# Head normalisation and dilated-group merging moved out of the output-projection staging into side generators that run beside the last projections

A Trainium2 kernel in Tile, reviewed for correctness before it was run.

## The reference

~~~python
import math
import jax
import jax.numpy as jnp
from jax import lax
import numpy as np
D_MODEL = 1024
BATCH = 1
SEQ = 1024
DEPTH = 1
HEAD_DIM = 64
A_HEADS = D_MODEL // 4 // HEAD_DIM
A_QK_DIM = HEAD_DIM // 2
B_HEADS = D_MODEL // 2 // HEAD_DIM
C_HEADS = D_MODEL // 4 // HEAD_DIM
C_PAIRS = ((128, 1), (512, 4), (2048, 16))
C_GROUPS = len(C_PAIRS)
A_W = A_HEADS * HEAD_DIM
B_W = B_HEADS * HEAD_DIM
C_W = C_HEADS * HEAD_DIM
MIX_W = A_W + B_W + C_W
A_OFF = 0
B_OFF = A_OFF + 3 * A_W
F_OFF = B_OFF + 3 * B_W
C_OFF = F_OFF + B_HEADS
N_IN = C_OFF + 3 * C_GROUPS * C_W
D_FF = 4 * D_MODEL
N_BUCKETS = 32
MAX_DISTANCE = 2048
N_BIAS_HEADS = A_HEADS + C_GROUPS * C_HEADS
Q_BLOCK = 128
NORM_EPS = 1e-6
NEG_INF = -1e30
kernel_name = "hybrid_diff_fox_dilated_trunk"
def rmsnorm(x, g):
    xf = x.astype(jnp.float32)
    y = xf * lax.rsqrt(jnp.mean(xf * xf, axis=-1, keepdims=True) + NORM_EPS)
    return (y * g.astype(jnp.float32)).astype(x.dtype)
def t5_bucket(dist):
    max_exact = N_BUCKETS // 2
    d = jnp.maximum(dist, 0)
    df = jnp.maximum(d, 1).astype(jnp.float32)
    large = max_exact + (jnp.log(df / max_exact) / math.log(MAX_DISTANCE / max_exact)
                         * (N_BUCKETS - max_exact)).astype(jnp.int32)
    large = jnp.minimum(large, N_BUCKETS - 1)
    return jnp.where(d < max_exact, d, large)
def diff_attention(q, k, v, lam, lam_init, sub_g, bias_a):
    bsz, seq = q.shape[0], q.shape[1]
    scale = A_QK_DIM ** -0.5
    kpos = jnp.arange(seq)
    def block(i):
        q0 = i * Q_BLOCK
        qb = lax.dynamic_slice_in_dim(q, q0, Q_BLOCK, axis=1)
        dist = (q0 + jnp.arange(Q_BLOCK))[:, None] - kpos[None, :]
        bias = jnp.transpose(bias_a[t5_bucket(dist)], (2, 0, 1)).astype(jnp.float32)
        logits = jnp.einsum('bqhcd,bkhcd->bchqk', qb, k).astype(jnp.float32) * scale + bias
        logits = jnp.where(dist >= 0, logits, NEG_INF)
        p = jax.nn.softmax(logits, axis=-1)
        a = p[:, 0] - lam * p[:, 1]
        return jnp.einsum('bhqk,bkhd->bqhd', a.astype(v.dtype), v)
    out = lax.map(block, jnp.arange(seq // Q_BLOCK))
    out = jnp.moveaxis(out, 0, 1).reshape(bsz, seq, A_HEADS, HEAD_DIM)
    return rmsnorm(out, sub_g) * (1.0 - lam_init)
def forgetting_attention(q, k, v, f_logit):
    bsz, seq = q.shape[0], q.shape[1]
    scale = HEAD_DIM ** -0.5
    log_f = jax.nn.log_sigmoid(f_logit.astype(jnp.float32))
    cum = jnp.transpose(jnp.cumsum(log_f, axis=1), (0, 2, 1))
    kpos = jnp.arange(seq)
    def block(i):
        q0 = i * Q_BLOCK
        qb = lax.dynamic_slice_in_dim(q, q0, Q_BLOCK, axis=1)
        cq = lax.dynamic_slice_in_dim(cum, q0, Q_BLOCK, axis=2)
        causal = (q0 + jnp.arange(Q_BLOCK))[:, None] >= kpos[None, :]
        decay = cq[:, :, :, None] - cum[:, :, None, :]
        logits = jnp.einsum('bqhd,bkhd->bhqk', qb, k).astype(jnp.float32) * scale + decay
        logits = jnp.where(causal, logits, NEG_INF)
        p = jax.nn.softmax(logits, axis=-1)
        return jnp.einsum('bhqk,bkhd->bqhd', p.astype(v.dtype), v)
    out = lax.map(block, jnp.arange(seq // Q_BLOCK))
    return jnp.moveaxis(out, 0, 1).reshape(bsz, seq, B_HEADS, HEAD_DIM)
def dilated_attention(q, k, v, bias_c):
    bsz, seq = q.shape[0], q.shape[1]
    scale = HEAD_DIM ** -0.5
    qs = [q[:, :, g] for g in range(C_GROUPS)]
    ks = [k[:, :, g] for g in range(C_GROUPS)]
    vs = [v[:, :, g] for g in range(C_GROUPS)]
    def block(i):
        q0 = i * Q_BLOCK
        qpos = q0 + jnp.arange(Q_BLOCK)
        outs, lses = [], []
        for g, (window, dil) in enumerate(C_PAIRS):
            n_keys = window // dil + 1
            dist = jnp.arange(n_keys) * dil
            kidx = qpos[:, None] - dist[None, :]
            valid = kidx >= 0
            kidx = jnp.maximum(kidx, 0)
            kg = jnp.take(ks[g], kidx, axis=1)
            vg = jnp.take(vs[g], kidx, axis=1)
            qg = lax.dynamic_slice_in_dim(qs[g], q0, Q_BLOCK, axis=1)
            bias = bias_c[t5_bucket(dist), g * C_HEADS:(g + 1) * C_HEADS]
            logits = (jnp.einsum('bqhd,bqkhd->bhqk', qg, kg).astype(jnp.float32) * scale
                      + jnp.transpose(bias).astype(jnp.float32)[None, :, None, :])
            logits = jnp.where(valid[None, None], logits, NEG_INF)
            m = jnp.max(logits, axis=-1, keepdims=True)
            e = jnp.exp(logits - m)
            s = jnp.sum(e, axis=-1, keepdims=True)
            outs.append(jnp.einsum('bhqk,bqkhd->bqhd', (e / s).astype(vg.dtype), vg))
            lses.append((m + jnp.log(s))[..., 0])
        alpha = jax.nn.softmax(jnp.stack(lses, axis=0), axis=0)
        alpha = jnp.transpose(alpha, (0, 1, 3, 2))[..., None]
        return jnp.sum(alpha * jnp.stack(outs, axis=0).astype(jnp.float32), axis=0)
    out = lax.map(block, jnp.arange(seq // Q_BLOCK))
    return jnp.moveaxis(out, 0, 1).reshape(bsz, seq, C_HEADS, HEAD_DIM).astype(q.dtype)
def setup_inputs(seed: int = 0) -> dict:
    key = jax.random.key(seed)
    ks = jax.random.split(key, 16)
    L, D = DEPTH, D_MODEL
    def nrm(k, shape, s):
        return jax.random.normal(k, shape, jnp.float32) * s
    return {
        'x': nrm(ks[0], (BATCH, SEQ, D), 1.0),
        'norm1_g': 1.0 + nrm(ks[1], (L, D), 0.02),
        'w_in': nrm(ks[2], (L, D, N_IN), D ** -0.5),
        'b_f': 2.0 + nrm(ks[3], (L, B_HEADS), 0.1),
        'lam_q1': nrm(ks[4], (L, A_QK_DIM), 0.1),
        'lam_k1': nrm(ks[5], (L, A_QK_DIM), 0.1),
        'lam_q2': nrm(ks[6], (L, A_QK_DIM), 0.1),
        'lam_k2': nrm(ks[7], (L, A_QK_DIM), 0.1),
        'diff_norm_g': 1.0 + nrm(ks[8], (L, HEAD_DIM), 0.02),
        'w_o': nrm(ks[9], (L, MIX_W, D), MIX_W ** -0.5),
        'norm2_g': 1.0 + nrm(ks[10], (L, D), 0.02),
        'w_1': nrm(ks[11], (L, D, D_FF), D ** -0.5),
        'w_2': nrm(ks[12], (L, D_FF, D), D_FF ** -0.5),
        'rel_bias': nrm(ks[13], (N_BUCKETS, N_BIAS_HEADS), 0.5),
        'final_g': 1.0 + nrm(ks[14], (D,), 0.02),
    }
def reference(x, norm1_g, w_in, b_f, lam_q1, lam_k1, lam_q2, lam_k2, diff_norm_g,
              w_o, norm2_g, w_1, w_2, rel_bias, final_g):
    bsz, seq = x.shape[0], x.shape[1]
    bias_a = rel_bias[:, :A_HEADS]
    bias_c = rel_bias[:, A_HEADS:]
    for l in range(DEPTH):
        h = rmsnorm(x, norm1_g[l])
        proj = jnp.einsum('bsd,dn->bsn', h, w_in[l])
        qa = proj[..., A_OFF:A_OFF + A_W].reshape(bsz, seq, A_HEADS, 2, A_QK_DIM)
        ka = proj[..., A_OFF + A_W:A_OFF + 2 * A_W].reshape(bsz, seq, A_HEADS, 2, A_QK_DIM)
        va = proj[..., A_OFF + 2 * A_W:B_OFF].reshape(bsz, seq, A_HEADS, HEAD_DIM)
        lam_init = 0.8 - 0.6 * math.exp(-0.3 * l)
        lam = (jnp.exp(jnp.sum(lam_q1[l].astype(jnp.float32) * lam_k1[l].astype(jnp.float32)))
               - jnp.exp(jnp.sum(lam_q2[l].astype(jnp.float32) * lam_k2[l].astype(jnp.float32)))
               + lam_init)
        out_a = diff_attention(qa, ka, va, lam, lam_init, diff_norm_g[l], bias_a)
        qb = proj[..., B_OFF:B_OFF + B_W].reshape(bsz, seq, B_HEADS, HEAD_DIM)
        kb = proj[..., B_OFF + B_W:B_OFF + 2 * B_W].reshape(bsz, seq, B_HEADS, HEAD_DIM)
        vb = proj[..., B_OFF + 2 * B_W:F_OFF].reshape(bsz, seq, B_HEADS, HEAD_DIM)
        f_logit = proj[..., F_OFF:C_OFF] + b_f[l]
        out_b = forgetting_attention(qb, kb, vb, f_logit)
        qc = proj[..., C_OFF:C_OFF + C_GROUPS * C_W].reshape(bsz, seq, C_GROUPS, C_HEADS, HEAD_DIM)
        kc = proj[..., C_OFF + C_GROUPS * C_W:C_OFF + 2 * C_GROUPS * C_W].reshape(bsz, seq, C_GROUPS, C_HEADS, HEAD_DIM)
        vc = proj[..., C_OFF + 2 * C_GROUPS * C_W:N_IN].reshape(bsz, seq, C_GROUPS, C_HEADS, HEAD_DIM)
        out_c = dilated_attention(qc, kc, vc, bias_c)
        mixed = jnp.concatenate([out_a.reshape(bsz, seq, A_W).astype(x.dtype),
                                 out_b.reshape(bsz, seq, B_W).astype(x.dtype),
                                 out_c.reshape(bsz, seq, C_W).astype(x.dtype)], axis=-1)
        x = x + jnp.einsum('bsm,md->bsd', mixed, w_o[l])
        h2 = rmsnorm(x, norm2_g[l])
        u = jnp.square(jax.nn.relu(jnp.einsum('bsd,df->bsf', h2, w_1[l])))
        x = x + jnp.einsum('bsf,fd->bsd', u, w_2[l])
    return rmsnorm(x, final_g)
_drawn_inputs = setup_inputs
def setup_inputs(seed=0):
    import zlib
    import numpy as np
    out = dict(_drawn_inputs(seed))
    spreads = {}
    factors = {'norm1_g': 3.124,
     'b_f': 2.948,
     'lam_q1': 2.78,
     'lam_k1': 3.419,
     'lam_q2': 6.747,
     'lam_k2': 6.459,
     'diff_norm_g': 7.68,
     'norm2_g': 3.423,
     'final_g': 2.9}
    for name, (base, spread) in spreads.items():
        noise = np.random.default_rng([zlib.crc32(name.encode()), seed]).standard_normal(out[name].shape)
        drawn = base * np.exp(spread * noise) if base else spread * noise
        out[name] = jnp.asarray(drawn.astype(out[name].dtype))
    for name, factor in factors.items():
        out[name] = (out[name] * factor).astype(out[name].dtype)
    return out
~~~

## The kernel before

This version passed the check below.

Parts that the change does not touch are left out, as marked.

~~~python
import math
from contextlib import ExitStack
import numpy as np
import concourse.bass as bass
import concourse.tile as tile
from concourse import bass_utils, mybir
from concourse._compat import with_exitstack
F32 = mybir.dt.float32
F32R = mybir.dt.float32r
AF = mybir.ActivationFunctionType
ALU = mybir.AluOpType
PSUM = bass.MemoryType.PSUM
DRAM = bass.MemoryType.DRAM
P = 128
S = 1024
DM = 1024
DFF = 4096
NB = 8
NEG = -1e30
EPS = 1e-6
BIG = 3e38
ORDER = "C00 C01 A00 C10 A01 C11 A02 C20 A03 B02 C21 B03 B00 B01"
PACE = {"C00": 1.0, "C01": 0.78, "A00": 0.239, "C10": 0.75, "A01": 0.552, "C11": 0.829, "A02": 0.243, "C20": 1.15, "A03": 0.116, "C21": 0.224, "B02": 0.69, "B03": 0.373, "B00": 0.474, "B01": 0.917}
BUBBLE = 4.12
AHEAD = 2
BT = 3
TURNS = {"A": 30, "B": 1, "C": 1}
LAG = 2
STEP = {"s": 0.8, "t": 1.8, "o": 0.7}
A_OFF = 0
B_OFF = 768
F_OFF = 2304
C_OFF = 2312
DILS = (1, 4, 16)
VA = 1151
VC = 383
VG3 = 127
VOFF = (VA, VA + VC, VA + 2 * VC)
VL = VA + 2 * VC + VG3
# ... lines 40 to 45 left out
def _onehot():
# ... lines 47 to 58 left out
    return oh
def dap(ap, offset, dims):
    return bass.AP(tensor=ap.tensor, offset=ap.offset + offset, ap=dims)
@with_exitstack
def trunk_kernel(ctx, tc, x, norm1_g, w_in, b_f, lam_q1, lam_k1, lam_q2, lam_k2,
                 diff_norm_g, w_o, norm2_g, w_1, w_2, rel_bias, final_g, onehot, out):
    nc = tc.nc
    V, G, A, T = nc.vector, nc.gpsimd, nc.scalar, nc.tensor
# ... lines 67 to 70 left out
    def pool(name, bufs, space=None):
        kw = {} if space is None else dict(space=space)
        return ctx.enter_context(tc.tile_pool(name=name, bufs=bufs, **kw))
# ... lines 74 to 88 left out
    def htile(shape, dt, name):
        return hp.tile(shape, dt, tag="h", name=name)
    def utile(shape, dt, name):
        return up.tile(shape, dt, tag="u", name=name)
    def ptile(shape, dt, name):
        return pp.tile(shape, dt, tag="p", name=name)
    def qtile(shape, dt, name):
        return qp.tile(shape, dt, tag="q", name=name)
    def wtile(shape, dt, name):
        return wp.tile(shape, dt, tag="w", name=name)
    def rtile(shape, name):
        return rp.tile(shape, F32, tag="r", name=name)
    def vtile(shape, dt, name):
        return vp.tile(shape, dt, tag="v", name=name)
    def ttile(shape, name):
        return tp.tile(shape, F32, tag="t", name=name)
    def stile(shape, name, bufs=None):
        kw = {} if bufs is None else dict(bufs=bufs)
        return sp.tile(shape, F32, tag=name, name=name, **kw)
    state = {}
    warm = const.tile([P, 1], F32, name="warm")
    G.memset(warm, 1.0)
    A.activation(warm, warm, AF.Sqrt)
    ident = const.tile([P, P], F32, name="ident")
# ... lines 113 to 115 left out
    ident_r = const.tile([P, P], F32R, name="ident_r")
# ... lines 117 to 121 left out
    above_r = const.tile([P, P], F32R, name="above_r")
    V.tensor_copy(above_r, above)
    def newton_rsqrt(y, t, w, eng):
        eng.tensor_tensor(w, y, y, op=ALU.mult)
        eng.tensor_tensor(w, w, t, op=ALU.mult)
        eng.tensor_scalar(w, w, -0.5, 1.5, op0=ALU.mult, op1=ALU.add)
        eng.tensor_tensor(y, y, w, op=ALU.mult)
    def row_rstd(src, junk):
        ss = stile([P, 1], "ss", 3)
        A.activation(junk, src, AF.Square, accum_out=ss)
        return rstd(ss)
    def rstd(ss):
        t = stile([P, 1], "nt", 3)
        V.tensor_scalar(t, ss, 1.0 / DM, EPS, op0=ALU.mult, op1=ALU.add)
        y = stile([P, 1], "ny", 3)
        w = stile([P, 1], "nw", 3)
        A.activation(w, t, AF.Sqrt)
        V.reciprocal(y, w)
        newton_rsqrt(y, t, w, V)
        return y
    def bcast_row(vec, n, name):
        t = ttile([P, n], name)
        dma(t, dap(vec, 0, [[0, P], [1, n]]))
        return t
    def norm_transpose(sb, src, g_bc, dst, name):
        xh = ptile([P, DM], F32, name)
        y = row_rstd(src, xh)
        V.scalar_tensor_tensor(xh, src, y, g_bc, op0=ALU.mult, op1=ALU.mult)
        half, c0 = sb // 4, (sb % 4) * P
        for q in range(2):
            pt = ps_t.tile([P, 512], F32, tag="t", name="pt")
# ... lines 153 to 161 left out
    def split_tiles(name):
        return [[[htile([P, 2, 512], F32R, f"{name}{l}{h}{k}") for k in range(4)]
                 for h in range(2)] for l in range(2)]
    hT = split_tiles("hT")
    rep = [None] * 4
    def bias_vectors():
        rb = const.tile([33, 16], F32, name="rb")
        G.memset(rb[32:33, :], NEG)
        dma(rb[0:32, :], rel_bias)
        vec_d = dp.tile([16, VL], F32, name="vec_d")
        for c in range(2):
# ... lines 173 to 176 left out
            for c2 in range(0, n, 512):
                n2 = min(512, n - c2)
                pv = ps_o.tile([P, 512], F32, tag="o", name="pv")
                T.matmul(pv[:16, :n2], rb, oh[:, c2:c2 + n2], start=True, stop=True)
                V.tensor_copy(vs[:, c2:c2 + n2], pv[:16, :n2])
            dma(vec_d[:, 1024 * c:1024 * c + n], vs[:, :n])
        yield
        for r in (1, 0, 2, 3):
            off, n, r0, rows = ((0, VA, 0, P), (VOFF[0], VC, 4, P), (VOFF[1], VC, 8, P),
                                (VOFF[2], VG3, 12, 64))[r]
            t = dp.tile([rows, 4, n], F32, name=f"rep{r0}")
            dma(t[:, :, :], dap(vec_d[:, :], r0 * VL + off, [[0, rows], [VL, 4], [1, n]]))
            rep[r] = t
            yield
    def toeplitz(dst, r, h, n, rows, width):
        a = rep[r][:, :, :]
        dma(dst, dap(a, h * n + rows - 1, [[4 * n - 1, rows], [1, width]]))
    lam_init = 0.8 - 0.6 * math.exp(-0.3 * 0)
    dg2 = const.tile([P, 1], F32, name="dg2")
    nlam = const.tile([P, 1], F32, name="nlam")
    bf_bc = const.tile([P, 8], F32, name="bf_bc")
    def small_operands():
        lams = ttile([P, 6, 32], "lams")
        for i, v in enumerate((lam_q1, lam_k1, lam_q2, lam_k2)):
            dma(lams[:, i, :], dap(v, 0, [[0, P], [1, 32]]))
        for hh in range(2):
            dma(dg2[hh * 64:(hh + 1) * 64, :], dap(diff_norm_g, 0, [[1, 64], [1, 1]]))
        dma(bf_bc, dap(b_f, 0, [[0, P], [1, 8]]))
        V.tensor_scalar(dg2, dg2, 1.0 - lam_init, None, op0=ALU.mult)
        ldot = const.tile([P, 2], F32, name="ldot")
        for i in range(2):
            V.tensor_tensor_reduce(out=lams[:, 4 + i, :], in0=lams[:, 2 * i, :], in1=lams[:, 2 * i + 1, :],
                                   scale=1.0, scalar=0.0, op0=ALU.mult, op1=ALU.add,
                                   accum_out=ldot[:, i:i + 1])
        lexp = const.tile([P, 2], F32, name="lexp")
        A.activation(lexp, ldot, AF.Exp)
        V.tensor_tensor(nlam, lexp[:, 0:1], lexp[:, 1:2], op=ALU.subtract)
        V.tensor_scalar(nlam, nlam, lam_init, -1.0, op0=ALU.add, op1=ALU.mult)
    mix_d = dp.tile([768, S], F32, name="mix_d")
    def load_split(src_rows, shape, name, alloc=wtile):
        raw = rtile(shape, "raw")
        dma(raw, src_rows)
        wh = alloc(shape, F32R, name + "h")
        wl = alloc(shape, F32R, name + "l")
        A.activation(wh, raw, AF.Copy)
        G.tensor_tensor(wl, raw, wh.bitcast(F32), op=ALU.subtract)
        return wh, wl
    def proj_T(cols, between=None):
        ws = [load_split(w_in[:, c0:c0 + P].rearrange("(k p) n -> p k n", p=P), [P, 8, P], "wq")
              for c0, _ in cols]
        for half in range(2):
            for (wh, wl), (_, evac) in zip(ws, cols):
                ps = ps_d.tile([P, 512], F32, tag="d", name="psd")
                for k in range(8):
                    hh = hT[0][half][k // 2][:, k % 2, :]
                    hl = hT[1][half][k // 2][:, k % 2, :]
                    T.matmul(ps, wh[:, k, :], hh, start=(k == 0), stop=False)
                    T.matmul(ps, wh[:, k, :], hl, start=False, stop=False)
                    T.matmul(ps, wl[:, k, :], hh, start=False, stop=(k == 7))
                    if k == 7:
                        evac(ps, half)
                    yield 0.65
            if half == 0 and between is not None:
                between()
    def v_weights(c0, nv, alloc=wtile):
        return [load_split(w_in[kh * 512:(kh + 1) * 512, c0:c0 + nv].rearrange("(k p) n -> p k n", p=P),
                           [P, 4, nv], "wv", alloc) for kh in range(2)]
    def v_block(ws, vt, sb, nf=0, f_out=None, box={}):
# ... lines 245 to 247 left out
        if sb % 4 == 0:
            for p in range(2):
                vt[p].append(vtile([P, 4, 256], F32R, "vt"))
        if sb % per == 0:
            box["ps"] = ps_d.tile([P, 512], F32, tag="d", name="psd")
# ... lines 253 to 263 left out
        if sb % per == per - 1:
# ... lines 265 to 272 left out
            if nf:
                V.tensor_tensor(f_out[:, sb, :], ps[:, 256:264], bf_bc, op=ALU.add)
        yield 0.65
    def proj_v(c0, nf=0, f_out=None):
        ws = v_weights(c0, 256 + nf)
        vt, box = [[], []], {}
        for sb in range(NB):
            yield from v_block(ws, vt, sb, nf, f_out, box)
        return vt
    def proj_A(c0, scale, dst):
        hi = utile([P, S], F32R, "ahi")
        lo = utile([P, S], F32R, "alo")
        def evac(ps, half):
            cs = slice(half * 512, (half + 1) * 512)
            A.activation(hi[:, cs], ps, AF.Copy, scale=scale)
            V.scalar_tensor_tensor(lo[:, cs], ps, scale, hi[:, cs].bitcast(F32),
                                   op0=ALU.mult, op1=ALU.subtract)
        yield from proj_T([(c0, evac)])
        dma(dst[:, 0, :], hi.bitcast(F32))
        dma(dst[:, 1, :], lo.bitcast(F32))
    def stack_A(src, u, keys):
        st = utile([P, S], F32R, "sa")
        base = 64 * u * S
        for r in range(2):
            dims = [[2 * S, 32], [0, 2], [1, S]] if keys else [[S, 64], [1, S]]
            dma(st[64 * r:64 * r + 64, :].bitcast(F32), dap(src, base + (r * S if keys else 0), dims))
        return st
    def permuted(ps_rows, dst_rows, half, dil):
# ... lines 301 to 306 left out
    def stack_q(dil):
        qs = [utile([P, S], F32R, "qs") for _ in range(2)]
        def evac(ps, half):
            for hh in range(2):
                own, oth = slice(hh * 64, hh * 64 + 64), slice(64 - hh * 64, 128 - hh * 64)
                i, o = permuted(ps[own, :], qs[hh][own, :], half, dil)
                A.activation(o, i, AF.Copy, scale=0.125)
                i, o2 = permuted(ps[own, :], qs[hh][oth, :], half, dil)
                V.scalar_tensor_tensor(o2, i, 0.125, o.bitcast(F32), op0=ALU.mult, op1=ALU.subtract)
        return qs, evac
    def stack_k(dil):
        kh, kl = [], []
        for hh in range(2):
            kh.append(utile([P, S], F32R, "kh"))
            kl.append(utile([P, S], F32R, "kl"))
            G.memset(kl[hh][64 - hh * 64:128 - hh * 64, :].bitcast(F32), 0.0)
        def evac(ps, half):
            for hh in range(2):
                own = slice(hh * 64, hh * 64 + 64)
                i, o = permuted(ps[own, :], kh[hh][own, :], half, dil)
                A.activation(o, i, AF.Copy)
                i, o2 = permuted(ps[own, :], kl[hh][own, :], half, dil)
                V.tensor_tensor(o2, i, o.bitcast(F32), op=ALU.subtract)
        return kh, kl, evac
    def project_qk(cq, ck, dil, between=None):
        qs, evac_q = stack_q(dil)
        if between is None:
            yield from proj_T([(cq, evac_q)])
        kh, kl, evac_k = stack_k(dil)
        if between is None:
            yield from proj_T([(ck, evac_k)])
        else:
            yield from proj_T([(cq, evac_q), (ck, evac_k)], between)
        for hh, t in enumerate(kh):
            own, oth = slice(hh * 64, hh * 64 + 64), slice(64 - hh * 64, 128 - hh * 64)
# ... lines 342 to 345 left out
    def transposed(blocks):
        n = P * len(blocks)
        pt = ps_t.tile([P, 512], F32, tag="t", name="pt")
# ... lines 349 to 357 left out
    def out_sum(po, n, dst, view=lambda a: a):
        u = stile([64, 256], "u", 2)
        A.activation(u[:, :n], po[64:128, :n], AF.Copy)
        V.tensor_tensor(dst, view(po[0:64, :n]), view(u[:, :n]), op=ALU.add)
    def pv_block(po, cols, vt, kb, h, pT, c0, n, first, last):
        lhs = vt[kb // 4][:, kb % 4, h * P:(h + 1) * P]
        for part in range(2):
            T.matmul(po[:, cols:cols + n], lhs, pT[part][:, c0:c0 + n],
                     start=(first and part == 0), stop=(last and part == 1))
    def causal_pv(ip, rows, vt, h, dst):
        po = ps_o.tile([P, 512], F32, tag="o", name="po")
# ... lines 369 to 388 left out
    def softmax_row(pt, mats, table, wq, acc, total, mask=False):
        for ch in range((wq + 511) // 512):
            n = min(512, wq - 512 * ch)
            s = ps_s.tile([P, 512], F32, tag="s", name="s")
# ... lines 393 to 406 left out
    def store_rows(st, n, dsts):
        pst = ps_t.tile([P, 512], F32, tag="t", name="pt")
# ... lines 409 to 414 left out
    sa_d = dp.tile([4, S], F32, name="sa_d")
    aqk_d = dp.tile([2, 2, P, 2, S], F32, name="aqk_d")
# ... lines 417 to 423 left out
    def table_A(h):
        t = tables["A", 0, h] = ttile([P, S], "tab")
        toeplitz(t, 0, h, VA, P, S)
    def attend_A(h, qk, vt):
        qs, ks = qk
        p, hh = h // 2, h % 2
        box = {}
        def before(ip):
# ... lines 432 to 454 left out
            return rows
        def after(ip, rows):
            orow = box["oa"][hh * 64:(hh + 1) * 64, :]
            yield from causal_pv(ip, rows, vt[p], hh, orow[:, ip * 256:(ip + 1) * 256])
# ... lines 459 to 465 left out
    oc_d = dp.tile([3, 2, P, S], F32, name="oc_d")
    st_d = dp.tile([3, 2, 4, S], F32, name="st_d")
    co_d = dp.tile([3, 4, S], F32, name="co_d")
# ... lines 469 to 471 left out
    def store_vC(g, vn, half):
        for p in range(2):
            if half == 0:
                vc_d[g, p] = dp.tile([S, 256], F32, name=f"v_d{g}{p}")
# ... lines 476 to 508 left out
    def attend_C(g, p, qk, vt):
# ... lines 510 to 527 left out
        def before(hh, ip):
            if hh == 0 and ip == 0:
                setup()
            if g < 2:
                pt = qtile([P, 2, 256], F32, "prow")
                s = ps_s.tile([P, 512], F32, tag="s", name="s")
# ... lines 534 to 542 left out
            else:
                pt = qtile([P, 4, P], F32, "prow")
                s = ps_s.tile([P, 512], F32, tag="s", name="s")
# ... lines 546 to 551 left out
        def after(hh, ip, pt):
            orow = box["oc"][hh * 64:(hh + 1) * 64, :]
            if g < 2:
# ... lines 555 to 561 left out
                po = ps_o.tile([P, 512], F32, tag="o", name="po")
# ... lines 563 to 571 left out
            else:
                pT = transposed([pt[:, j, :] for j in range(4)])
                yield "t"
                po = ps_o.tile([P, 512], F32, tag="o", name="po")
# ... lines 576 to 593 left out
    def coefs_C():
# ... lines 595 to 598 left out
        for g in range(3):
            for t, tile_ in ((0, cm), (1, cs)):
# ... lines 601 to 607 left out
                for h in range(4):
                    dma(d[8 * h:8 * h + 8, :].rearrange("p (r j) -> p r j", r=dl),
                        dap(st_d[g, t, h:h + 1, :], 0, [[nj, 8], [S // dl, dl], [1, nj]]))
                nat[t][g] = d.rearrange("p (r j) -> p j r", r=dl)
        def view(g, a):
# ... lines 613 to 616 left out
        for g in range(3):
            e = ce[:, g, :]
            V.tensor_tensor(view(g, e), nat[0][g], view(g, nmin), op=ALU.subtract)
            A.activation(e, e, AF.Exp, scale=-1.0)
            if g == 0:
                V.tensor_tensor(view(g, tot), view(g, e), nat[1][g], op=ALU.mult)
            else:
                V.tensor_tensor(view(g, tmp), view(g, e), nat[1][g], op=ALU.mult)
                V.tensor_tensor(tot, tot, tmp, op=ALU.add)
        V.reciprocal(tmp, tot)
        for g in range(3):
            V.tensor_tensor(ce[:, g, :], ce[:, g, :], tmp, op=ALU.mult)
            dma(co_d[g].rearrange("h (q n) -> (h q) n", n=P), ce[:, g, :])
    rb_d = dp.tile([8, S], F32, name="rb_d")
    ncum_d = dp.tile([8, S], F32, name="ncum_d")
    def decay_B(fl):
        f = fl.rearrange("p b h -> p (b h)")
        lx = qtile([P, 512], F32, "lx")
        t = [lx[:, 64 * i:64 * (i + 1)] for i in range(4)]
        V.scalar_tensor_tensor(t[0], f, -1.0, f, op0=ALU.mult, op1=ALU.max)
        A.activation(t[0], t[0], AF.Exp, scale=-1.0)
        V.tensor_scalar(t[1], t[0], 1.0, None, op0=ALU.add)
        V.tensor_scalar(t[2], t[1], -1.0, None, op0=ALU.add)
        V.tensor_tensor(t[2], t[0], t[2], op=ALU.subtract)
        V.reciprocal(t[3], t[1])
        V.tensor_tensor(t[2], t[2], t[3], op=ALU.mult)
        A.activation(t[1], t[1], AF.Ln)
        V.tensor_tensor(t[1], t[1], t[2], op=ALU.add)
        V.scalar_tensor_tensor(t[0], f, 0.0, t[1], op0=ALU.min, op1=ALU.subtract)
        lf = t[0].rearrange("p (b h) -> p b h", h=8)
        pre = t[3].rearrange("p (b h) -> p b h", h=8)
        V.memset(pre[:, 0, :], 0.0)
        for b in range(1, NB):
            V.tensor_tensor(pre[:, b, :], pre[:, b - 1, :], lf[:, b - 1, :], op=ALU.add)
        tri = lx[:, 256:512].rearrange("p (t q) -> p t q", t=2)
        G.memset(tri, 1.0)
        G.affine_select(out=tri[:, 0, :], in_=tri[:, 0, :], pattern=[[1, P]], compare_op=ALU.is_ge,
                        fill=0.0, base=0, channel_multiplier=-1)
        pc = ps_o.tile([P, 512], F32, tag="o", name="po")
        T.matmul(pc[:, :64], tri[:, 0, :], t[0], start=True, stop=False)
        T.matmul(pc[:, :64], tri[:, 1, :], t[3], start=False, stop=True)
        V.tensor_copy(t[1], pc[:, :64])
        pt = ps_t.tile([P, 512], F32, tag="t", name="pt")
        T.transpose(pt[:64, :P], t[1], ident)
        nr = qtile([64, P], F32, "nr")
        A.activation(nr, pt[:64, :P], AF.Copy, scale=-1.0)
        dma(dap(ncum_d[:, :], 0, [[P, NB], [S, 8], [1, P]]), nr)
    def project_B(p, between=None):
        return project_qk(B_OFF + p * P, B_OFF + 512 + p * P, 1, between)
    def table_B(h):
        t = tables["B", h] = ttile([P, S], "nck")
        dma(t, dap(ncum_d[:, :], h * S, [[0, P], [1, S]]))
    def decay_table(h, ip):
        nck = tables["B", h]
        wd, c0 = (2 * ip + 2) * P, 2 * ip * P
        dec = ttile([P, S], "dec")
        ref = stile([P, 1], "ref", 3)
        V.tensor_scalar(ref, nck[:, c0:c0 + 1], -1.0, None, op0=ALU.mult)
        G.tensor_scalar(dec[:, :wd], nck[:, :wd], ref, 1.0, op0=ALU.add, op1=ALU.mult)
        return dec
    def attend_B(p, qk, vt):
        qs, kh, kl = qk
        box = {}
        def before(hh, ip):
            h = 2 * p + hh
            if ip == 0:
                if hh == 0:
                    box["ob"] = ttile([P, S], "ob")
                    box["st"] = stile([P, 2, NB], "stb", 2)
                    box["dec"] = decay_table(h, 0)
            rows = []
            dec = box["dec"]
            if (hh, ip) == (0, 2):
                table_B(h + 1)
            for qi in (2 * ip, 2 * ip + 1):
                wq = (qi + 1) * P
                acc = stile([P, 2], "accb", 6)
                pt = prow(wq)
                yield from softmax_row(pt, qk_mats(qs, kh, kl, hh, slice(qi * P, (qi + 1) * P)),
                                       dec, wq, acc, box["st"][:, hh, qi:qi + 1], mask=True)
                rows.append(pt)
                if qi % 2 == 0 and (hh, ip) != (1, 3):
                    box["dec"] = decay_table(h + ip // 3, (ip + 1) % 4)
            return rows
        def after(hh, ip, rows):
            h, ob = 2 * p + hh, box["ob"]
            orow = ob[hh * 64:(hh + 1) * 64, :]
            yield from causal_pv(ip, rows, vt[p % 2], hh, orow[:, ip * 256:(ip + 1) * 256])
            if ip == 3:
                dma(mix_d[256 + h * 64:256 + (h + 1) * 64, :], orow)
            if ip == 3 and hh == 1:
                st = box["st"].rearrange("p h b -> p (h b)")
                V.reciprocal(st, st)
                store_rows(st, 16, [rb_d[2 * p:2 * p + 2].rearrange("h (b q) -> (h b) q", q=P)])
        for hh in range(2):
            for ip in range(4):
                yield ((lambda hh=hh, ip=ip: before(hh, ip)),
                       (lambda rows, hh=hh, ip=ip: after(hh, ip, rows)))
    def bcast_heads(src, first, cs):
        t = htile([P, 2, 512], F32, "hb")
        for hh in range(2):
            dma(t[hh * 64:(hh + 1) * 64], dap(src, (first + hh) * S + cs.start,
                                              [[0, 64], [2 * S, 2], [1, 512]]))
        return t
    def raw_mixed(src, cs, name):
        t = htile([P, 2, 512], F32, name)
        dma(t, src[:, cs].rearrange("(m p) s -> p m s", p=P))
        return t
    def mixed_A(cs):
        o = raw_mixed(mix_d[0:256], cs, "oa")
        t = bcast_heads(sa_d[:, :], 0, cs)
        w = htile([P, 2, 512], F32, "naw")
        yield
        G.tensor_tensor(w, o, o, op=ALU.mult)
        yield
        for m in range(2):
            pm = ps_d.tile([P, 512], F32, tag="d", name="psd")
            T.matmul(pm, state["half_ones"], w[:, m, :], start=True, stop=True)
            V.tensor_tensor(t[:, m, :], t[:, m, :], pm, op=ALU.add)
        y = htile([P, 2, 512], F32, "nay")
        A.activation(y, t, AF.Ln)
        A.activation(y, y, AF.Exp, scale=-0.5)
        yield
        newton_rsqrt(y, t, w, V)
        V.scalar_tensor_tensor(o, o, dg2, y, op0=ALU.mult, op1=ALU.mult)
        return o
    def mixed_B(mp, cs):
        o = raw_mixed(mix_d[256 * mp:256 * (mp + 1)], cs, "ob")
        r = bcast_heads(rb_d[:, :], 4 * (mp - 1), cs)
        yield
        G.tensor_tensor(o, o, r, op=ALU.mult)
        return o
    def mixed_C(cs):
        os_, cb = [], []
        for g in range(3):
            os_.append(htile([P, 2, 512], F32, "oc"))
            dma(os_[g], oc_d[g][:, :, cs].rearrange("m p s -> p m s"))
            cb.append(bcast_heads(co_d[g], 0, cs))
        yield
        for g, (o, c) in enumerate(zip(os_, cb)):
            for m in range(2):
                V.tensor_tensor(o[:, m, :], o[:, m, :], c[:, m, :], op=ALU.mult)
                if g:
                    V.tensor_tensor(os_[0][:, m, :], os_[0][:, m, :], o[:, m, :], op=ALU.add)
        return os_[0]
    def mixed(mp, half):
        cs = slice(half * 512, (half + 1) * 512)
        o = yield from mixed_A(cs) if mp == 0 else mixed_C(cs) if mp == 3 else mixed_B(mp, cs)
        yield
        hi = htile([P, 2, 512], F32R, "mxh")
        lo = htile([P, 2, 512], F32R, "mxl")
        A.activation(hi, o, AF.Copy)
        V.tensor_tensor(lo, o, hi.bitcast(F32), op=ALU.subtract)
        return hi, lo
    def wo_tiles(mp, alloc):
        return [load_split(w_o[m * P:(m + 1) * P, :], [P, DM], "wo", alloc)
                for m in (2 * mp, 2 * mp + 1)]
    x1, xa = [], []
    def out_proj(sb, mx, wo, src, dst):
        s0 = (sb % 4) * P
        for dh in range(2):
            cs = slice(dh * 512, (dh + 1) * 512)
            ps = ps_d.tile([P, 512], F32, tag="d", name="psd")
            for i, (wh, wl) in enumerate(wo):
                hi, lo = mx[0][:, i, s0:s0 + P], mx[1][:, i, s0:s0 + P]
                T.matmul(ps, hi, wh[:, cs], start=(i == 0), stop=False)
                T.matmul(ps, hi, wl[:, cs], start=False, stop=False)
                T.matmul(ps, lo, wh[:, cs], start=False, stop=(i == 1))
                if i == 0:
                    yield 0.65
            V.tensor_tensor(dst[:, cs], src[:, cs], ps, op=ALU.add)
            yield 0.65
    mx, staged = {}, {}
    def advance(mp, half):
        gen = staged.setdefault((mp, half), mixed(mp, half))
        try:
            next(gen)
        except StopIteration as e:
            mx[mp, half] = e.value
    def first_part():
        advance(3, 0)
    def out_proj_parts():
        needs = {0: [u for u in sched if u[0] == "A"] + [sched[-2]],
                 2: [("B", 0, 2), ("B", 0, 3)], 1: sched}
        parts = (3, 0, 2, 1)
        steps = {(3, 1): [(3, 1)], (0, 0): [(0, 1)], (0, 1): [(0, 1)], (0, 2): [(0, 1)], (0, 3): [(0, 1)]}
        steps.update({(3, sb): [(0, 0)] for sb in range(2, 7)})
        steps[3, 7] = [(0, 1)]
        for mp, nxt, sb in ((0, 2, 4), (2, 1, AHEAD)):
            later = max(sb + 1, 4)
            for half, first in ((0, sb), (1, later)):
                for k in range(3):
                    steps.setdefault((mp, first + k), []).append((nxt, half))
        advance(3, 0)
        advance(3, 1)
        wo = wo_tiles(3, wtile)
        yield BUBBLE / 2
        advance(3, 0)
        advance(3, 1)
        for sb in range(NB):
            x1.append(htile([P, DM], F32, "x1"))
            dma(x1[sb], x[sb * P:(sb + 1) * P, :])
        yield BUBBLE / 2
        for i, mp in enumerate(parts[:3]):
            nxt = parts[i + 1]
            for sb in range(NB):
                for q, half in steps.get((mp, sb), ()):
                    if (q, half) not in staged and half == 0:
                        while not done.issuperset(needs[q]):
                            yield None
                        if q == 0:
                            h1 = state["half_ones"] = const.tile([P, P], F32, name="half_ones")
                            G.memset(h1, 0.0)
                            for hh in range(2):
                                G.memset(h1[hh * 64:(hh + 1) * 64, hh * 64:(hh + 1) * 64], 1.0 / 64)
                        wo_next = wo_tiles(q, wtile if q == 2 else utile)
                    advance(q, half)
                yield from out_proj(sb, mx[mp, sb // 4], wo, x1[sb], x1[sb])
            wo = wo_next
        state["last"] = [mx[1, 0], mx[1, 1]], wo
    sched = [(k[0], int(k[1]), int(k[2])) for k in ORDER.split()]
    done = set()
    def startup():
        xt, ws = [], []
        def load_x(n):
            for _ in range(n):
                t = utile([P, DM], F32, "xt")
                dma(t, x[len(xt) * P:(len(xt) + 1) * P, :])
                xt.append(t)
        load_x(2)
        g1_bc = bcast_row(norm1_g, DM, "g1_bc")
        ws.append(v_weights(C_OFF + 1536, 256))
        load_x(4)
        ws.append(v_weights(C_OFF + 1536 + 256, 256, utile))
        vt, boxes = [[[], []] for _ in range(2)], [{}, {}]
        bias = bias_vectors()
        for sb in range(NB):
            if sb >= len(xt):
                load_x(1)
            norm_transpose(sb, xt[sb], g1_bc, hT, "xh")
            if 1 < sb < 7:
                next(bias)
            for g in range(2):
                for _ in v_block(ws[g], vt[g], sb, box=boxes[g]):
                    pass
            if sb % 4 == 3:
                store_vC(1, vt[1], sb // 4)
        small_operands()
        return vt[0]
    def prepare(u):
        kind, g, p = u
        if kind == "A":
            if p == 0:
                state["va"] = yield from proj_v(A_OFF + 512)
                yield from project_A(0)
            qk = stacks_A(p)
            if p == 1:
                yield from project_A(1)
            return qk, state["va"]
        if kind == "C":
            if (g, p) == (0, 0):
                state["vc"] = startup()
            if (g, p) == (2, 0):
                yield from values_C(2)
            qk = yield from project_C(g, p)
            return qk, (state["vc"][p] if g == 0 else reload_C(g, p))
        if p % 2 == 0:
            fl = stile([P, NB, 8], "fl", 1) if p else None
            state["B", p // 2] = yield from proj_v(B_OFF + 1024 + 256 * (p // 2), 8 if p else 0, fl)
            if p:
                state["fl"] = fl
        qk = yield from project_B(p, first_part if u == sched[-1] else None)
        if p == 0:
            while not done.issuperset(u for u in sched if u[0] == "C"):
                yield None
            coefs_C()
        return qk, state["B", p // 2]
    def table(u):
        kind, g, p = u
        if kind == "A":
            table_A(p)
        elif kind == "B":
            table_B(2 * p)
        else:
            table_C(g, p)
    def tasks():
        for i, (kind, g, p) in enumerate(sched):
            while len(ready) <= i:
                next(dense)
            if kind == "A":
                gen = attend_A(p, *ready[i])
            elif kind == "B":
                gen = attend_B(p, *ready[i])
            else:
                gen = attend_C(g, p, *ready[i])
            stages = list(gen)
            if i == 0:
                table(sched[0])
            for j, (before, after) in enumerate(stages):
                if j == len(stages) - 1 and i + 1 < len(sched) and sched[i + 1] == ("B", 0, 2):
                    while "fl" not in state:
                        next(dense)
                    decay_B(state["fl"])
                if j == len(stages) - 1 and i + 1 < len(sched):
                    table(sched[i + 1])
                yield kind, PACE[kind + str(g) + str(p)], before, after
                if j == 0 and i:
                    done.add(sched[i - 1])
    ready = []
    due = [0.0]
    def dense_stream():
        for u in sched:
            ready.append((yield from prepare(u)))
        yield from out_proj_parts()
    def step(gen, w):
        try:
            kind = next(gen)
        except StopIteration as e:
            return True, e.value
        due[0] += w * STEP[kind]
        while due[0] > 0:
            d = next(dense, None)
            if d is None:
                due[0] = 0.0
            else:
                due[0] -= d
        return False, None
    def paced(first, second):
        runs = [r for r in (first, second) if r is not None]
        val = None
        while runs:
            for r in list(runs):
                gen, w, n = r
                for _ in range(n):
                    end, v = step(gen, w)
                    if end:
                        runs.remove(r)
                        if r is first:
                            val = v
                        break
        return val
    dense = dense_stream()
    late = None
    for kind, w, before, after in tasks():
        val = paced((before(), w, TURNS[kind]), late)
        late = (after(val), w, 1)
    paced(None, late)
    done.update(sched)
    for _ in dense:
        pass
    h2 = [[None, None], [None, None]]
    last, wo = state["last"]
    g2_bc = bcast_row(norm2_g, DM, "g2_bc")
    for sb in range(NB):
        half = sb // 4
        xa.append(vtile([P, DM], F32, "xa") if sb < 6 else ttile([P, DM], "xa"))
        for _ in out_proj(sb, last[half], wo, x1[sb], xa[sb]):
            pass
        if sb % 4 == 3:
            for l in range(2):
                h2[l][half] = [htile([P, 2, 512], F32R, f"h2{l}{half}{k}") for k in range(4)]
            for b in range(sb - 3, sb + 1):
                norm_transpose(b, xa[b], g2_bc, h2, "xh")
    NF = 4
    NCH = DFF // (NF * P)
    gf_bc = bcast_row(final_g, DM, "gf_bc")
    banks = [(ps_d, "d", "psd"), (ps_s, "s", "s"), (ps_t, "t", "pt"), (ps_d, "d", "psd"),
             (ps_s, "s", "s"), (ps_t, "t", "pt"), (ps_t, "t", "pt"), (ps_o, "o", "po")]
    turn = [0]
    def bank():
        p, tag, name = banks[turn[0] % len(banks)]
        turn[0] += 1
        return p.tile([P, 512], F32, tag=tag, name=name)
    for c in range(NCH):
        us = []
        def hidden(ws, u3, half):
            (wh, wl), (uh, ul, tmp) = ws, u3
            cs = slice(half * 512, (half + 1) * 512)
            ps = bank()
            for k in range(8):
# ... lines 997 to 1001 left out
            A.activation(tmp[:, cs], ps, AF.Relu)
            V.scalar_tensor_tensor(tmp[:, cs], ps, 0.0, tmp[:, cs], op0=ALU.max, op1=ALU.mult)
            A.activation(uh[:, cs], tmp[:, cs], AF.Copy)
            V.tensor_tensor(ul[:, cs], tmp[:, cs], uh[:, cs].bitcast(F32), op=ALU.subtract)
        for f0 in range(0, NF, 2):
            ws, u3 = [], []
            for ft in range(c * NF + f0, c * NF + f0 + 2):
                ws.append(load_split(w_1[:, ft * P:(ft + 1) * P].rearrange("(k p) n -> p k n", p=P),
                                     [P, 8, P], "w1"))
                u3.append((utile([P, S], F32R, "uh"), utile([P, S], F32R, "ul"),
                           utile([P, S], F32, "ut")))
            for i, half in ((0, 0), (1, 0), (0, 1), (1, 1)) if c == 0 else ((0, 0), (0, 1), (1, 0), (1, 1)):
# ... lines 1014 to 1053 left out
_INS = ['x', 'norm1_g', 'w_in', 'b_f', 'lam_q1', 'lam_k1', 'lam_q2', 'lam_k2', 'diff_norm_g',
        'w_o', 'norm2_g', 'w_1', 'w_2', 'rel_bias', 'final_g']
_OUTS = [((1, 1024, 1024), 'float32')]
def kernel(**inputs):
# ... lines 1058 to 1064 left out
    for name in _INS + ['onehot']:
        a = _onehot() if name == 'onehot' else _np.ascontiguousarray(inputs[name])
        arrays[f"in_{name}_dram"] = a
        args.append(nc.dram_tensor(f"in_{name}_dram", a.shape, _mybir.dt.from_np(a.dtype), kind="ExternalInput").ap())
    for i, (shape, dtype) in enumerate(_OUTS):
        dt = _mybir.dt.from_np(_np.dtype(dtype))
        args.append(nc.dram_tensor(f"out_{i}_dram", shape, dt, kind="ExternalOutput").ap())
# ... lines 1072 to 1077 left out
~~~

## The change

The final per-head work of the differential heads (RMS normalisation) and the dilated heads (weighted sum of three groups) is taken out of `mixed` and done earlier, in `finish_A` and `finish_C`. The helper `beside` interleaves these generators with the B03 and B01 projections, so their DMA, vector and activation work hides under matmuls. Results go back to `mix_d`, which grows to 1024 rows. For these heads the output projection then only loads finished rows and splits them into high and low parts, with fewer staging steps and fewer `h` tiles.

~~~diff
--- before.py
+++ after.py
@@ -211,9 +211,9 @@
         lexp = const.tile([P, 2], F32, name="lexp")
         A.activation(lexp, ldot, AF.Exp)
         V.tensor_tensor(nlam, lexp[:, 0:1], lexp[:, 1:2], op=ALU.subtract)
         V.tensor_scalar(nlam, nlam, lam_init, -1.0, op0=ALU.add, op1=ALU.mult)
-    mix_d = dp.tile([768, S], F32, name="mix_d")
+    mix_d = dp.tile([DM, S], F32, name="mix_d")
     def load_split(src_rows, shape, name, alloc=wtile):
         raw = rtile(shape, "raw")
         dma(raw, src_rows)
         wh = alloc(shape, F32R, name + "h")
@@ -721,48 +721,77 @@
     def raw_mixed(src, cs, name):
         t = htile([P, 2, 512], F32, name)
         dma(t, src[:, cs].rearrange("(m p) s -> p m s", p=P))
         return t
-    def mixed_A(cs):
-        o = raw_mixed(mix_d[0:256], cs, "oa")
-        t = bcast_heads(sa_d[:, :], 0, cs)
-        w = htile([P, 2, 512], F32, "naw")
-        yield
-        G.tensor_tensor(w, o, o, op=ALU.mult)
-        yield
-        for m in range(2):
-            pm = ps_d.tile([P, 512], F32, tag="d", name="psd")
-            T.matmul(pm, state["half_ones"], w[:, m, :], start=True, stop=True)
-            V.tensor_tensor(t[:, m, :], t[:, m, :], pm, op=ALU.add)
-        y = htile([P, 2, 512], F32, "nay")
-        A.activation(y, t, AF.Ln)
-        A.activation(y, y, AF.Exp, scale=-0.5)
-        yield
-        newton_rsqrt(y, t, w, V)
-        V.scalar_tensor_tensor(o, o, dg2, y, op0=ALU.mult, op1=ALU.mult)
-        return o
+    def with_rows(o_src, c_src, first, cs):
+        t = rtile([P, 2, 512], "fin")
+        dma(t[:, 0, :], o_src[:, cs])
+        for hh in range(2):
+            dma(t[hh * 64:(hh + 1) * 64, 1, :], dap(c_src, (first + hh) * S + cs.start, [[0, 64], [1, 512]]))
+        return t
+    def finish_A():
+        half_ones = const.tile([P, P], F32, name="half_ones")
+        G.memset(half_ones, 0.0)
+        for hh in range(2):
+            G.memset(half_ones[hh * 64:(hh + 1) * 64, hh * 64:(hh + 1) * 64], 1.0 / 64)
+        for p in range(2):
+            for half in range(2):
+                cs = slice(half * 512, (half + 1) * 512)
+                rows = mix_d[p * P:(p + 1) * P]
+                t = with_rows(rows, sa_d[:, :], 2 * p, cs)
+                o, e = t[:, 0, :], t[:, 1, :]
+                yield
+                wy = wtile([P, 2, 512], F32, "nwy")
+                w, y = wy[:, 0, :], wy[:, 1, :]
+                A.activation(w, o, AF.Square)
+                pm = ps_d.tile([P, 512], F32, tag="d", name="psd")
+                T.matmul(pm, half_ones, w, start=True, stop=True)
+                V.tensor_tensor(e, e, pm, op=ALU.add)
+                A.activation(y, e, AF.Ln)
+                A.activation(y, y, AF.Exp, scale=-0.5)
+                yield
+                newton_rsqrt(y, e, w, V)
+                V.scalar_tensor_tensor(o, o, dg2, y, op0=ALU.mult, op1=ALU.mult)
+                dma(rows[:, cs], o)
+    def finish_C():
+        for p in range(2):
+            acc = wtile([P, S], F32, "fac")
+            for half in range(2):
+                cs = slice(half * 512, (half + 1) * 512)
+                for g in range(3):
+                    t = with_rows(oc_d[g, p], co_d[g], 2 * p, cs)
+                    yield
+                    if g == 0:
+                        V.tensor_tensor(acc[:, cs], t[:, 0, :], t[:, 1, :], op=ALU.mult)
+                    else:
+                        V.tensor_tensor(t[:, 0, :], t[:, 0, :], t[:, 1, :], op=ALU.mult)
+                        V.tensor_tensor(acc[:, cs], acc[:, cs], t[:, 0, :], op=ALU.add)
+            dma(mix_d[768 + p * P:768 + (p + 1) * P], acc)
+    def beside(main, side, every):
+        n = 0
+        while True:
+            try:
+                d = next(main)
+            except StopIteration as e:
+                for _ in side:
+                    pass
+                return e.value
+            yield d
+            n += 1
+            if n % every == 0:
+                next(side, None)
     def mixed_B(mp, cs):
         o = raw_mixed(mix_d[256 * mp:256 * (mp + 1)], cs, "ob")
         r = bcast_heads(rb_d[:, :], 4 * (mp - 1), cs)
         yield
         G.tensor_tensor(o, o, r, op=ALU.mult)
         return o
-    def mixed_C(cs):
-        os_, cb = [], []
-        for g in range(3):
-            os_.append(htile([P, 2, 512], F32, "oc"))
-            dma(os_[g], oc_d[g][:, :, cs].rearrange("m p s -> p m s"))
-            cb.append(bcast_heads(co_d[g], 0, cs))
-        yield
-        for g, (o, c) in enumerate(zip(os_, cb)):
-            for m in range(2):
-                V.tensor_tensor(o[:, m, :], o[:, m, :], c[:, m, :], op=ALU.mult)
-                if g:
-                    V.tensor_tensor(os_[0][:, m, :], os_[0][:, m, :], o[:, m, :], op=ALU.add)
-        return os_[0]
     def mixed(mp, half):
         cs = slice(half * 512, (half + 1) * 512)
-        o = yield from mixed_A(cs) if mp == 0 else mixed_C(cs) if mp == 3 else mixed_B(mp, cs)
+        if mp in (1, 2):
+            o = yield from mixed_B(mp, cs)
+        else:
+            o = raw_mixed(mix_d[256 * mp:256 * (mp + 1)], cs, "om")
         yield
         hi = htile([P, 2, 512], F32R, "mxh")
         lo = htile([P, 2, 512], F32R, "mxl")
         A.activation(hi, o, AF.Copy)
@@ -798,11 +827,9 @@
     def out_proj_parts():
         needs = {0: [u for u in sched if u[0] == "A"] + [sched[-2]],
                  2: [("B", 0, 2), ("B", 0, 3)], 1: sched}
         parts = (3, 0, 2, 1)
-        steps = {(3, 1): [(3, 1)], (0, 0): [(0, 1)], (0, 1): [(0, 1)], (0, 2): [(0, 1)], (0, 3): [(0, 1)]}
-        steps.update({(3, sb): [(0, 0)] for sb in range(2, 7)})
-        steps[3, 7] = [(0, 1)]
+        steps = {(3, 3): [(0, 0)], (3, 5): [(0, 0)], (3, 6): [(0, 1)], (0, 1): [(0, 1)]}
         for mp, nxt, sb in ((0, 2, 4), (2, 1, AHEAD)):
             later = max(sb + 1, 4)
             for half, first in ((0, sb), (1, later)):
                 for k in range(3):
@@ -810,9 +837,8 @@
         advance(3, 0)
         advance(3, 1)
         wo = wo_tiles(3, wtile)
         yield BUBBLE / 2
-        advance(3, 0)
         advance(3, 1)
         for sb in range(NB):
             x1.append(htile([P, DM], F32, "x1"))
             dma(x1[sb], x[sb * P:(sb + 1) * P, :])
@@ -823,13 +849,8 @@
                 for q, half in steps.get((mp, sb), ()):
                     if (q, half) not in staged and half == 0:
                         while not done.issuperset(needs[q]):
                             yield None
-                        if q == 0:
-                            h1 = state["half_ones"] = const.tile([P, P], F32, name="half_ones")
-                            G.memset(h1, 0.0)
-                            for hh in range(2):
-                                G.memset(h1[hh * 64:(hh + 1) * 64, hh * 64:(hh + 1) * 64], 1.0 / 64)
                         wo_next = wo_tiles(q, wtile if q == 2 else utile)
                     advance(q, half)
                 yield from out_proj(sb, mx[mp, sb // 4], wo, x1[sb], x1[sb])
             wo = wo_next
@@ -884,9 +905,16 @@
             fl = stile([P, NB, 8], "fl", 1) if p else None
             state["B", p // 2] = yield from proj_v(B_OFF + 1024 + 256 * (p // 2), 8 if p else 0, fl)
             if p:
                 state["fl"] = fl
-        qk = yield from project_B(p, first_part if u == sched[-1] else None)
+        gen = project_B(p, first_part if u == sched[-1] else None)
+        if u == ("B", 0, 3):
+            while not done.issuperset(v for v in sched if v[0] == "A"):
+                yield None
+            gen = beside(gen, finish_A(), 3)
+        elif u == sched[-1]:
+            gen = beside(gen, finish_C(), 1)
+        qk = yield from gen
         if p == 0:
             while not done.issuperset(u for u in sched if u[0] == "C"):
                 yield None
             coefs_C()
~~~

## The check

The check is the build for the chip, then a run in the instruction-level simulator with its race detector on. The run must end, and the outputs must be finite and agree with the reference within bounds. The ways it can end:

A. it passes
B. a data race: two accesses to the same memory (SBUF, PSUM or DRAM) that nothing orders, a PSUM bank conflict among them
C. a semaphore race: a wait that different increments can meet, or an increment or clear that is not ordered with a wait and can change what the wait sees
D. deadlock or hang: instructions wait on each other for ever, whether the build finds the cycle, the simulator stops, or the run times out
E. NaN or inf turns up in an output or on the way
F. wrong values: finite, but they differ from the reference by more than the check allows
G. a read of memory that was never written or still holds another tile's data, or an access out of bounds
H. the build refuses the kernel: no space, an operand or instruction that the hardware rules do not allow, or a check of the builder such as low-precision accumulation
I. the chip stops the program with an error

## The review, before the run

**Emission order of `finish_C` against its reader (highest risk).** `first_part` calls `advance(3, 0)`, which now reads `mix_d[768:1024]`. If that read were emitted before the writes, it would see unwritten DRAM.
- With `between` set, `proj_T` has two columns of eight k steps, so half 0 yields 16 times before `between()`.
- `beside(..., 1)` advances the side once after each yield, giving 16 side steps before `between()` runs.
- `finish_C` has 2·2·3 = 12 yields and ends on step 13. Its last `dma(mix_d[768 + p * P:...], acc)` therefore precedes the read by three steps.
- This margin deserves the least trust, but it holds.

**Inputs of `finish_C`.** `coefs_C()` runs at the end of B00's prepare, after all C units are in `done`. B01's prepare comes next, so `co_d` and `oc_d` are already written in code order.

**Inputs of `finish_A`.** It waits for every A unit in `done`. A03 has index 8 and is added after the first stage of B02 (index 9), once A03's last `after` has drained. `while len(ready) <= i` first forces B03's prepare at i = 11, so the Python loop cannot spin for ever. The `fl` loop needs only B02's prepare. `finish_A` has 8 yields and finishes on its ninth step, after main yield 27 of 32. `beside` also drains any remainder.

**In-place rewrite of `mix_d`.** Each chunk loads `rows[:, cs]`, computes, and stores the same range. The store depends on the load through `t`. The later `raw_mixed` read is a tracked dependency on the DRAM tile.

**Staging counts.** `mixed` needs two advances for mp 0 and 3.
- (3,0) gets one in `first_part` and one in `out_proj_parts`; (3,1) gets two there.
- (0,0) gets (3,3) and (3,5); (0,1) gets (3,6) and (0,1), before its use at (0,4).
- mp 1 and 2 still get three. No `mx` key is missing. `wo_next` for part 0 is set at (3,3).

**Slots.**
- The final `banks` list implies two `d` banks. `pm` is emitted inside an open projection group but takes the other bank, and it is freed by the add into `e`. No accumulation group shares its bank.
- `w` order in B03 is q pair, nwy0, nwy1, k pair, nwy2, nwy3. With four slots (four weights are already live at startup), each can be granted.
- In B01 four weights are live, so `fac` may wait for q's second half. That half does not depend on `fac`.
- `r` order in B03 is raw q, fin0, fin1, fin2, raw k, fin3. With two slots, raw k takes fin1's slot. With one slot, fin2 would wait for nwy2, which follows the k weights, which need raw k: a cycle. The pool size is not shown, but one staging buffer would be odd in a kernel this pipelined.
- `h` use falls. Around (3,6) it is about 8 `x1`, up to 6 split tiles and one `om`, below the 16 that `hT` already needs.

**Shapes and layout.** `fin`, `nwy` and `fac` are 4096 bytes per partition, within the existing tags' 4224. Row `(first + hh)` with `first = 2 * p` equals the old `[2 * S, 2]` stride. Rows 768–1023 match `wo_tiles(3)`. `acc[:, cs]` is written by g = 0 before it is accumulated.

**PSUM and operand rules.** The add reads one PSUM operand. GpSimd touches SBUF only. The fp32 matmul has 512 columns, one bank, and `start=True`.

**Numerics.** The formula is the same: Ln, Exp with −0.5, one Newton step, `dg2`. Square moves from GpSimd to ScalarE, where the Trainium skill (ScalarE: Activation LUTs) gives it a one-ULP budget. Reusing `w` as Newton scratch after the matmul is a tracked write-after-read.

Chances: A 0.88, B 0.02, C 0.01, D 0.04, E 0.005, F 0.02, G 0.01, H 0.01, I 0.005.

Forecast: A

## The result

The version passed the check. It also gave the right result on a Trainium2 chip.

## An earlier try

An earlier version of this change produced NaN or inf:

~~~text
NonfiniteError: mix_d_135 has 65536 nan elements, 50%
~~~

From that version to this one:

~~~diff
--- before.py
+++ after.py
@@ -906,19 +906,19 @@
             state["B", p // 2] = yield from proj_v(B_OFF + 1024 + 256 * (p // 2), 8 if p else 0, fl)
             if p:
                 state["fl"] = fl
         gen = project_B(p, first_part if u == sched[-1] else None)
         if u == ("B", 0, 3):
             while not done.issuperset(v for v in sched if v[0] == "A"):
                 yield None
             gen = beside(gen, finish_A(), 3)
         elif u == sched[-1]:
-            gen = beside(gen, finish_C(), 2)
+            gen = beside(gen, finish_C(), 1)
         qk = yield from gen
         if p == 0:
             while not done.issuperset(u for u in sched if u[0] == "C"):
                 yield None
             coefs_C()
         return qk, state["B", p // 2]
     def table(u):
         kind, g, p = u
         if kind == "A":
~~~

## Which parts matter

Each of these was run through the same check:

- the change without its part at lines 215 to 215 (from `mix_d = dp.tile([768, S], F32, name="mix_d")`) of the kernel before: was refused by the build ("IndexError: slice (Some(768), Some(896), None) for dimension 0 is out of range [0, 768] for [768, 1024] /   line 957, in dense_stream: ready.append((yield from prepare(u))) /   line 916, in prepare: qk = yield from gen")
- the change without its part at lines 827 to 888 (from `if q == 0:`) of the kernel before: produced NaN or inf ("NonfiniteError: mix_d_135 has 131072 nan elements, 100%")

## Why

**The merge of the dilated heads must be emitted before its reader.** `first_part` calls `advance(3, 0)`, which now loads `mix_d[768:1024]` for the first 512 columns. Tile keeps the order in which the code emits a write and an overlapping read of one DRAM tile. A read emitted first therefore reads unwritten memory, however well the tile is tracked.

Count the steps. B01's `proj_T` has two columns of eight `k` steps, so it yields 16 times in half 0. `between()` runs when the generator resumes after the 16th. `beside` advances its side after each yield, so with `beside(gen, finish_C(), 1)` the side has taken 16 steps by then.

`finish_C` yields 2·2·3 = 12 times. Step 7 emits the store of rows 768–895, and step 13 emits that of rows 896–1023. Both come before `between()`, with three steps to spare.

The earlier try had `beside(gen, finish_C(), 2)`: eight side steps before `between()`. Step 7 had run and step 13 had not. The load has 128·2·512 = 131072 elements, and the second row block is 65536 of them. That is the reported "65536 nan elements, 50%". The drain in `beside`, `for _ in side:`, could not help: it runs when the projection ends, after the read.

**The generators must be run at all.** The run without lines 827 to 888 also loses the `beside` calls in `prepare`. Nothing then writes rows 768–1023, and the load was "131072 nan elements, 100%".

**Room for the result.** `mix_d = dp.tile([DM, S], ...)` gives rows 768–1023 a place. With 768 rows the build stopped at the slice 768 to 896, which is the first store of `finish_C`.

**The differential heads have a looser order.** `finish_A` starts after every A unit is in `done`. A03 joins after B02's first stage, by which time A03's last `after` has been drained by `paced`. Preparing B03 is forced only at index 11, B03's own turn in `ORDER`, two units after B02, so the wait ends. The reader, `advance(0, 0)` at `(3, 3)`, comes after all of `prepare`. The step count 3 is therefore not critical to this order: any remainder is drained before `qk` returns.

**Inputs of the merge.** `coefs_C()` is emitted at the end of B00's prepare, after all C units are done. B01's prepare comes next, so `co_d` is written before `with_rows` reads it.

**Staging counts.** `mixed` now has one yield for parts 0 and 3, hence two advances. (3,0) gets one in `first_part` and one in `out_proj_parts`; (3,1) gets two there. (0,0) gets `(3, 3)` and `(3, 5)`, and (0,1) gets `(3, 6)` and `(0, 1)`. An advance too few would leave a key of `mx` missing (not run).

**PSUM.** `pm` takes a `ps_d` tile while a projection group is open. The later `banks` list suggests two such banks. By the Trainium skill's PSUM page, a first matmul clears bits only in its own bank and quadrants, so the open group keeps its sum.

**Not settled.** The pool sizes are left out. The pass shows that the `r` and `w` pools suffice, not by how much. Apart from the earlier try's 2 for `finish_C`, no run shows which step counts would fail, and none shows which pool sizes would.

## On a chip

The simulator fills unwritten memory with NaN, which exposed the earlier order; what a chip's DRAM would hold there, and so whether that try would show as NaN or as finite wrong values, is shown nowhere. The ScalarE page of the Trainium skill describes ScalarE's `Ln` and `Exp` as table fits with error budgets. The version shown gave the right result on a Trainium2 chip.

## The review in hindsight

The review was right, and the deciding step was its first item. It counted 16 main yields before `between()` and 13 side steps for `finish_C`, and concluded that the last store "precedes the read by three steps". It also named this the place that deserves the least trust. The earlier try, which differs from this version only in the step count, failed exactly there.

It could have gone one step further and worked out the halved rate: eight steps, one row block stored, half the load unwritten. It also did not say that the drain in `beside` comes too late to protect `first_part`.

Its doubt about slots was stated as conditional on pool sizes that are left out. The pass fits its reading that no cycle arises.

## What to carry to other kernels

When work moves into a generator that another generator steps along, count the side steps taken before each reader is emitted, including a callback in the middle of the main generator. Draining the side at the end protects only readers that come after the end. Dependency tracking keeps the emitted order, so a read emitted too early gets what the memory held before: unwritten data here, but old finite values where the memory is rewritten in place, as `finish_A` does with rows 0–255. Where the simulator reports NaN, the share of NaN elements, set beside the step count, helps tell which stores had not yet been emitted.
